# A change to a kernel

A Trainium2 kernel in raw Bass. Each change is traced through the code before it is run; then its result is given, and at the end why.

## The inputs

From the reference program:

~~~python
D_MODEL = 1024
BATCH = 1
SEQ = 256
DEPTH = 2
DEC_BATCH = 8
DEC_SEQ = 1
PAST_LEN = 2048
PAGE_SIZE = 128
N_RET_LAYERS = (DEPTH + 1) // 2
N_HG_LAYERS = DEPTH // 2
RET_HEADS = 4
RET_DK = D_MODEL // RET_HEADS
RET_DV = 2 * D_MODEL // RET_HEADS
RET_QK = RET_HEADS * RET_DK
RET_V = RET_HEADS * RET_DV
HG_EXPAND = 128
HG_HEADS = D_MODEL // HG_EXPAND
HG_DK = HG_EXPAND
HG_DV = D_MODEL // HG_HEADS
HG_W = HG_HEADS * HG_DK
D_FF = 2816
N_EXPERTS = 8
TOP_K = 2
D_FF_EXPERT = 3584
CHUNK = 64
ROPE_THETA = 10000.0
NORM_EPS = 1e-6
GN_EPS = 1e-5
kernel_name = "retnet_hgrn2_hybrid_moe_step"
F32 = jnp.float32
_drawn_inputs = setup_inputs
def setup_inputs(seed: int = 0) -> dict:
    key = jax.random.key(seed)
    ks = jax.random.split(key, 24)
    nrm = lambda k, shape, s: jax.random.normal(k, shape, F32) * s
    d = D_MODEL
    return {
        "x_prompt": nrm(ks[0], (BATCH, SEQ, d), 1.0),
        "x_sample": nrm(ks[1], (DEC_BATCH, DEC_SEQ, d), 1.0),
        "state_retention": nrm(ks[2], (N_RET_LAYERS, DEC_BATCH, RET_HEADS, RET_DK, RET_DV), 0.1),
        "state_hgrn": nrm(ks[3], (N_HG_LAYERS, DEC_BATCH, HG_HEADS, HG_DK, HG_DV), 0.5),
        "norm_mix_g": 1.0 + nrm(ks[4], (DEPTH, d), 0.02),
        "norm_ffn_g": 1.0 + nrm(ks[5], (DEPTH, d), 0.02),
        "final_norm_g": 1.0 + nrm(ks[6], (d,), 0.02),
        "ret_w_in": nrm(ks[7], (N_RET_LAYERS, d, 2 * RET_QK + 2 * RET_V), d ** -0.5),
        "ret_gn_g": 1.0 + nrm(ks[8], (N_RET_LAYERS, RET_V), 0.02),
        "ret_w_out": nrm(ks[9], (N_RET_LAYERS, RET_V, d), RET_V ** -0.5),
        "hg_w_in": nrm(ks[10], (N_HG_LAYERS, d, 4 * HG_W), d ** -0.5),
        "hg_lb_param": 1.0 + nrm(ks[11], (DEPTH, HG_W), 0.1),
        "hg_norm_g": 1.0 + nrm(ks[12], (N_HG_LAYERS, HG_HEADS * HG_DV), 0.02),
        "hg_w_out": nrm(ks[13], (N_HG_LAYERS, HG_HEADS * HG_DV, d), (HG_HEADS * HG_DV) ** -0.5),
        "ffn_w_gate": nrm(ks[14], (N_RET_LAYERS, d, D_FF), d ** -0.5),
        "ffn_w_up": nrm(ks[15], (N_RET_LAYERS, d, D_FF), d ** -0.5),
        "ffn_w_down": nrm(ks[16], (N_RET_LAYERS, D_FF, d), D_FF ** -0.5),
        "moe_router": nrm(ks[17], (N_HG_LAYERS, d, N_EXPERTS), d ** -0.5),
        "moe_w_gate": nrm(ks[18], (N_HG_LAYERS, N_EXPERTS, d, D_FF_EXPERT), d ** -0.5),
        "moe_w_up": nrm(ks[19], (N_HG_LAYERS, N_EXPERTS, d, D_FF_EXPERT), d ** -0.5),
        "moe_w_down": nrm(ks[20], (N_HG_LAYERS, N_EXPERTS, D_FF_EXPERT, d), D_FF_EXPERT ** -0.5),
    }
def setup_inputs(seed=0):
    import zlib
    import numpy as np
    out = dict(_drawn_inputs(seed))
    spreads = {}
    factors = {}
    for name, (base, spread) in spreads.items():
        noise = np.random.default_rng([zlib.crc32(name.encode()), seed]).standard_normal(out[name].shape)
        drawn = base * np.exp(spread * noise) if base else spread * noise
        out[name] = __import__('jax').numpy.asarray(drawn.astype(out[name].dtype))
    for name, factor in factors.items():
        out[name] = (out[name] * factor).astype(out[name].dtype)
    return out
~~~

## The kernel

This version passes the check below. Parts that the changes do not touch are left out, as marked.

~~~python
from contextlib import ExitStack
import numpy as np
import concourse.bass as bass
from concourse import mybir
ALU = mybir.AluOpType
ACT = mybir.ActivationFunctionType
F32 = mybir.dt.float32
F32R = mybir.dt.float32r
I32 = mybir.dt.int32
U32 = mybir.dt.uint32
AX = mybir.AxisListType
P = 128
D = 1024
KD = D // P
NP_ = 256
NS = 8
NT = NP_ + NS
# ... lines 18 to 32 left out
HI_SLOT = 4
MOE_SLOT = (0, 3, 5, 6, 1, 2, 4, RING)
MRING = len(MOE_SLOT)
FPL = 4
UNITS = 6
TG = C // 32
HALF = FE // 2
GW = HALF // 4
HB = HALF // P
EXPERT = tuple((kind, h, z) for h in range(2) for kind in ("g", "u") for z in range(4)) + \
    tuple(("d", h, z) for h in range(2) for z in range(4))
EP = len(EXPERT)
# ... lines 45 to 51 stand in the diff
    _at += _w
NCONST = _at
FIRST = CONST["cos"][0]
def constants():
    c = np.zeros((P, NCONST), np.float32)
    def put(name, v):
        a, b = CONST[name]
        c[:v.shape[0], a:b] = v.reshape(v.shape[0], -1)
    f = np.float32
    half = RDK // 2
    inv = np.power(f(10000.0), -np.arange(half, dtype=f) / f(half)).astype(f)
    pos = np.concatenate([np.arange(NP_), PAST + np.zeros(NS)]).astype(f)
    ang = (pos[None, :] * inv[:, None]).astype(f)
    put("cos", np.cos(ang))
    put("sin", np.sin(ang))
    lg = np.log1p(-np.exp2(-5.0 - np.arange(RH)))
    s, t = np.arange(P)[:, None], np.arange(P)[None, :]
    scale = RDK ** -0.5
    dm = np.zeros((P, RH, 2, P))
    for h in range(RH):
        dm[:, h, 0] = np.where(t >= s, np.exp(np.maximum(t - s, 0) * lg[h]), 0.0) * scale
        dm[:, h, 1] = np.exp((t + P - s) * lg[h]) * scale
    put("dmask", dm.astype(f))
    do = np.zeros((P, 2, RH))
    for st in range(2):
        for h in range(RH):
            do[:, st, h] = np.exp((NP_ - 1 - st * P - np.arange(P)) * lg[h]) * scale
    put("dout", do.astype(f))
    sel = np.zeros((P, NS), f)
    for b in range(NS):
        for k in range(2):
# ... lines 83 to 89 stand in the diff
    put("col_hg", np.broadcast_to(np.eye(2, 32) / P, (P, 2, 32)).astype(f))
    hs = np.zeros((P, NS), f)
    rs = np.zeros((P, 8, P), f)
    for j in range(8):
        hs[32 * (j % 4) + j // 4, j] = 1
        rs[32 * (j % 4) + j // 4, j] = 1
    put("hsel", hs)
    put("rowsel", rs)
    put("ltri", (s < t).astype(f))
    put("slot", np.broadcast_to(np.arange(1, C + 1), (P, C)).astype(f))
    put("exp8", np.broadcast_to(np.arange(8), (P, 8)).astype(f))
    va = np.ones((P, 3), f)
    va[NS:, 2] = 0
    put("valid", va)
    put("reset", np.broadcast_to((np.arange(NP_) % CHUNK != 0), (P, NP_)).astype(f))
    lv = np.zeros((P, 7, P), f)
# ... lines 106 to 108 left out
    put("lvl", lv)
    put("place", 1 + np.arange(P) % 32)
    put("eps", np.broadcast_to(np.array([NEPS, GEPS]), (P, 2)).astype(f))
    return c
GAMMA = [float(np.float32(1.0 - 2.0 ** (-5 - h))) for h in range(RH)]
# ... lines 114 to 124 left out
    return [h for h in range(RH) if TURN_TILE[h] == t]
HG_STEP = (0, 1, 2, 3, 5, 6, 8, 9, 10, 11)
HG_LEVEL = (None, 8, 7, 0, 1, 2, 3, 4, 5, 6)
HG_TILE = [("hi", i) for i in range(8)] + [("hg", i) for i in range(8)]
HUNITS = 3
def products_after(t):
    return [p for p in range(len(HG_STEP)) if HG_STEP[p] == t]
def fills():
    order = []
    add = order.append
    for j in range(4):
# ... lines 136 to 141 stand in the diff
        nonlocal n
        add(((kind, i), n % 4))
        n += 1
    m = 0
    def ret_tile(kind, i):
        nonlocal m
        add(((kind, i), m % 3))
        m += 1
    def retention_fills(t):
        h, j = min(t // 8, RH), t % 8 if t < 8 * RH else t - 8 * RH
        ret_tile(*(("qk", QK_TILES[h][j]) if h < RH and j < 4 else ("v", 4 * h + j - 4) if h < RH else ("g", j)))
# ... lines 153 to 168 left out
                add((("orow", p // 4), 3))
            for u in (2 * p, 2 * p + 1):
                add((("vb", u), 6 + u % 2))
        for g in turns_after(t):
            add((("sot", g), 5))
    for t in range(8 * RH + 16):
        retention_fills(t)
    for h in range(RH):
        add((("mu", h), (4, 5, 7, 6)[h]))
    add((("var", 0), 4))
    for h in range(RH):
# ... lines 180 to 191 stand in the diff
    for i in range(8):
        tile("hq", i)
    for t in range(16):
        add((HG_TILE[t], t % 2))
        if 1 <= t <= 9:
            add((("itr", t - 1), (t - 1) % 2))
        if t == 10:
            add((("srow", 0), 0))
        if 1 <= t <= 8:
            add((("ib", 0, t - 1), 3))
            add((("ib", 1, t - 1), 2))
# ... lines 203 to 233 left out
def hybrid_step(nc, ins, outs):
    FILL, BANKS = fills()
    with ExitStack() as ctx:
        def sb(name, shape, dt=F32, scope=ctx):
            return scope.enter_context(nc.sbuf_tensor(name, shape, dt))
        def sem(name):
            return ctx.enter_context(nc.semaphore(name))
# ... lines 241 to 244 left out
        with ExitStack() as mixers:
            ring = sb("ring", [P, RING * PIECE], scope=mixers)
            x_mem = sb("xT", [P, KD * NT], scope=mixers)
            arena = sb("arena", [P, 14256], scope=mixers)
            h_mem = sb("hT", [P, KD * NT], scope=mixers)
            std = sb("std", [P, NT], scope=mixers)
            rstd = sb("rstd", [P, NT], scope=mixers)
        with ExitStack() as swiglu:
# ... lines 253 to 255 left out
            sb("xT_in_swiglu", [P, KD * NT], scope=swiglu)
            hid_lo_mem = sb("hidden_low", [P, 16 * NT], F32R, scope=swiglu)
            h_parts = sb("h_parts", [P, 2 * KD * NT], F32R, scope=swiglu)
            hid_hi_mem = sb("hidden_high", [P, FT * NT], F32R, scope=swiglu)
        with ExitStack() as projections:
            sb("ring_in_projections", [P, N_SLOT * PIECE], scope=projections)
            n_lo_mem = sb("normed_low", [P, KD * NT], F32R, scope=projections)
            sb("ring_rest_in_projections", [P, (RING - N_SLOT) * PIECE - KD * NT], scope=projections)
            sb("xT_in_projections", [P, KD * NT], scope=projections)
# ... lines 265 to 268 left out
            n_hi_mem = sb("normed_high", [P, KD * NT], F32R, scope=projections)
# ... lines 270 to 274 left out
        earena = sb("expert_arena", [P, 9776])
        ps = ctx.enter_context(nc.psum_tensor("ps", [P, 8, 512], F32))
        def piece(s):
            return ring[:, s * PIECE:(s + 1) * PIECE]
        def cc(name):
            a, b = CONST[name]
            return cst[:, a:b]
        ident, ones = cc("ident"), cc("ones")
        cos, sin = cc("cos"), cc("sin")
        dmask = cc("dmask").rearrange("p (h t) -> p h t", h=RH)
        dout = cc("dout").rearrange("p (s h) -> p s h", s=2)
        col_gn = cc("col_gn").rearrange("p (h m) -> p h m", h=2)
        col_hg = cc("col_hg").rearrange("p (h m) -> p h m", h=2)
        rowsel = cc("rowsel").rearrange("p (h m) -> p h m", h=8)
        lvl = cc("lvl").bitcast(I32).rearrange("p (l m) -> p l m", l=7)
        eps_n, eps_g = cc("eps")[:, 0:1], cc("eps")[:, 1:2]
        def part(tensor, a, *shape):
            n = int(np.prod(shape))
# ... lines 293 to 298 left out
        xT = part(x_mem, 0, KD, NT)
        hT = part(h_mem, 0, KD, NT)
        scratch = (HI_SLOT + 1) * PIECE
        n_hi = part(n_hi_mem, 0, KD, NT)
        n_lo = part(n_lo_mem, 0, KD, NT)
        o_hi = part(o_hi_mem, 0, 16, NT)
        o_lo = part(o_lo_mem, 0, 16, NT)
        oH_hi = part(o_hi_mem, 0, KD, NT)
        oH_lo = n_hi
        x_in = part(arena, 0, 3, D)
        vrow = part(arena, 3 * D, P)
# ... lines 310 to 322 left out
        spare = N_SLOT * PIECE + KD * NT
# ... lines 324 to 329 left out
        h_hi = part(h_parts, 0, KD, NT)
        h_lo = part(h_parts, KD * NT, KD, NT)
# ... lines 332 to 336 left out
        sq_at = [part(arena, 4224, KD, NT), hT, part(arena, 4224, KD, NT)]
        fw_hi = part(ring_lo[HI_SLOT], 0, FPL, D)
# ... lines 339 to 345 left out
        i_tok = part(arena, 10496, 2, D)
# ... lines 347 to 352 left out
        zeros = part(ring, scratch + 7168, 1, D)
# ... lines 354 to 365 left out
        x_tok = part(earena, 0, 3, D)
        h_tok = part(earena, 3072, 3, D)
# ... lines 368 to 370 left out
        y_out = part(cst, CONST["ones"][0], TG, 512)
# ... lines 372 to 375 left out
        xe = part(xe_mem, 0, KD, C)
        g_group = part(hide_mem, 384, 1, 256)
        hide = [part(hide_mem, h * HB * C, HB, C) for h in range(2)]
        squares_at = [h_tok[:, 0, :], xe_mem[:, 0:D], hide_mem[:, 0:D]]
# ... lines 380 to 408 left out
        oab = part(earena, RB + 184, 2, 3, 8)
        mm_ = part(earena, RB + 232, 3, 8)
        rk = part(earena, RB + 256, 4, 8)
        r1 = part(earena, RB + 288, 2, 3, 8)
        va = part(earena, RB + 336, 2, 3)
        vt = part(earena, RB + 344, 2, 3)
        rowf = part(earena, RB + 352, 2, 3)
        rowi = earena[:, RB + 360:RB + 366].bitcast(U32).rearrange("p (a b) -> p a b", a=2)
        red3 = part(earena, RB + 484, 3)
        fsum = part(earena, RB + 488, 3)
        frs = part(earena, RB + 492, 3)
# ... lines 420 to 425 stand in the diff
        s_rot = sem("rotation_loaded")
        s_c2 = sem("further_constants_loaded")
        pad_zero = sem("q_pad_cleared")
        q_pad_ok = sem("q_pad_ready")
        k_smp_ok = sem("sample_k_ready")
        s_v = sem("vectors_loaded")
        bank_full = [sem(f"bank_full{b}") for b in range(8)]
        bank_free = [sem(f"bank_free{b}") for b in range(8)]
        arrived = [sem(f"piece_arrived{s}") for s in range(DRING)]
        moe_arrived = [sem(f"expert_piece_arrived{s}") for s in range(MRING)]
        lb_in = sem("bound_shifted")
# ... lines 437 to 516 left out
        def bank(name, parts=P):
            return ps[0:parts, FILL[name][0], :]
        def filled(eng, name):
            b, k = FILL[name]
            eng.wait_ge(bank_full[b], k + 1)
        def frees(ins, name):
            ins.then_inc(bank_free[FILL[name][0]], 1)
        def freed(eng, name):
            b, k = FILL[name]
            eng.wait_ge(bank_free[b], k + 1)
# ... lines 527 to 574 left out
        F0 = len(blocks)
# ... lines 576 to 612 left out
        def block_closes(n):
            return blocks[n][7] + blocks[n][8] == DEPTH.get(blocks[n][0][0], KD)
# ... lines 615 to 621 left out
        def moe_source(e, kind, h, z):
            if kind == "d":
                rows = ins["moe_w_down"][0][bass.ds(e, 1), HALF * h:HALF * h + HALF, :]
                return rows.rearrange("e (p j) n -> p e (j n)", p=P)[:, :, PIECE * z:PIECE * z + D * moe_blocks(kind, z)]
            w = moe_g if kind == "g" else moe_u
            return w[:, bass.ds(e, 1), 2 * z:2 * z + 2, HALF * h:HALF * h + HALF]
        def moe_dest(kind, t, z):
            if kind == "d":
                return moe_piece(t)[:, 0:D * moe_blocks(kind, z)].rearrange("p (e n) -> p e n", e=1)
# ... lines 631 to 719 left out
        def _(pool):
# ... lines 721 to 748 left out
            pool.dma_start(y_scr[:, :].rearrange("(t p) d -> p t d", p=P),
                           zeros.to_broadcast([P, nz, D])).then_inc(zero_stored, 16)
# ... lines 751 to 786 left out
        def _(act):
# ... lines 788 to 792 left out
                act.wait_ge(act_step, steps[0])
            act.dma_start(x_in[:, 0:2, :], ins["x_prompt"][0].rearrange("(t p) d -> p t d", p=P)).then_inc(s_x, 16)
            act.dma_start(x_in[0:NS, 2, :], ins["x_sample"].rearrange("b s d -> (b s) d")).then_inc(s_x, 16)
            act.dma_start(cst[:, 0:FIRST], ins["consts"][:, 0:FIRST]).then_inc(s_c, 16)
            for src, r, n in ((ins["norm_mix_g"].rearrange("l (k p) -> (l k) p", p=P), VEC["mix"], 16),
                              (ins["norm_ffn_g"].rearrange("l (k p) -> (l k) p", p=P), VEC["ffn"], 16),
                              (ins["ret_gn_g"].rearrange("l (k p) -> (l k) p", p=P), VEC["gn"], 16),
                              (ins["hg_norm_g"].rearrange("l (k p) -> (l k) p", p=P), VEC["hgn"], 8),
                              (ins["hg_lb_param"].rearrange("l (k p) -> (l k) p", p=P), VEC["lb"], 16)):
                act.dma_start(vrow[r:r + n, :], src).then_inc(s_v, 16)
            def gain_high(n, hi, k):
                A.activation(hi[:, k, :], xT[:, k, :], ACT.Copy, scale=vec[:, GAIN[n] + k:GAIN[n] + k + 1])\
# ... lines 805 to 810 stand in the diff
            def high_part(n):
                if blocks[n][1] == ("rwq", 0) and blocks[n][2] == 0:
                    act.wait_ge(first_arrived, 16)
                else:
                    act.wait_ge(arrived[where[blocks[n][1]]], need[blocks[n][1]])
                if n >= FPL:
                    consumed(act, n - FPL)
                A.copy(block_hi(n), block_raw(n)).then_inc(fw_hi_ok, 1)
            def ahead(name):
                for n in blocks_of(name):
                    if n + FPL < NB:
                        high_part(n + FPL)
            act.wait_ge(s_c, 16)
            for j in (2, 3):
                filled(act, ("xt", j))
                frees(A.copy(xT[:, 4 * (j % 2):4 * (j % 2) + 4, P:2 * P],
                             bank(("xt", j)).rearrange("p (a t) -> p a t", a=4)), ("xt", j))
                for i in (0, 4, 5, 2) if j == 2 else (1, 3):
                    freed(act, ("xt", i))
                if j == 3:
                    high_part(0)
                for k in range(4 * (j % 2), 4 * (j % 2) + 4):
                    gain_high(0, n_hi, k)
            for c in range(4):
                square(0, c)
            for n in range(1, FPL):
# ... lines 837 to 842 stand in the diff
                    i = 4 * h + j - 4
                    ahead(("v", i))
                else:
                    ahead(("g", j))
                    freed(act, ("g", j))
                    A.activation(gT[:, j, :], gT[:, j, :], ACT.Silu).then_inc(g_silu, 1)
                if t == 0:
                    root(0)
                g = h - 1
                if h and j == 1:
                    act.wait_ge(s_c2, 16)
                    filled(act, ("kdt", g))
# ... lines 855 to 860 left out
                if h and j in (2, 3):
                    z = j - 2
                    filled(act, ("o", g, z))
                    frees(A.copy(oT[:, 4 * g + 2 * z:4 * g + 2 * z + 2, 0:NP_],
                                 bank(("o", g, z)).rearrange("p (a t) -> p a t", a=2)), ("o", g, z))
                if h and j == 4:
                    act.wait_ge(s_store, 16 * g) if g else None
                    for z in range(2):
                        filled(act, ("st", g, z))
                        frees(A.copy(s_out[:, 512 * z:512 * z + 512], bank(("st", g, z))), ("st", g, z))
                    freed(act, ("st", g, 1))
                    act.dma_start(ret_pout[g], s_out.rearrange("p (k e) -> p k e", k=2)).then_inc(s_store, 16)
                for p_ in pairs_after(t):
                    hd = p_ // 4
                    if p_ % 4 == 3:
# ... lines 876 to 878 left out
                        frees(A.copy(o_rows, bank(("orow", hd))), ("orow", hd))
# ... lines 880 to 894 left out
                    A.activation(sqg[0], oT[:, 4 * h:4 * h + 4, :], ACT.Square).then_inc(sq_ok, 1)
            filled(act, ("var", 0))
            frees(A.activation(std[:, :], bank(("var", 0))[:, 0:NT], ACT.Sqrt, bias=eps_g), ("var", 0))
            for h in range(RH):
                freed(act, ("rs", h))
                A.copy(o_hi[:, 4 * h:4 * h + 4, :], oT[:, 4 * h:4 * h + 4, :]).then_inc(o_hi_ok, 1)
            for i in range(8):
                ahead(("wo", i))
                freed(act, ("wo", i))
                gain_high(1, h_hi, i)
                if i % 2:
# ... lines 906 to 911 stand in the diff
                if kind == "fg":
                    freed(act, ("fg", i))
                    A.activation(sg[:, i % 2, :], sg[:, i % 2, :], ACT.Silu).then_inc(gs_ok, 1)
                if kind == "fu":
                    act.wait_ge(hid_full, i + 1)
                    A.copy(hid_hi[:, i, :], hid[:, i % 2, :]).then_inc(hid_hi_ok, 1)
                if kind == "fd" and block_closes(n) and i == 2:
                    act.wait_ge(lb_in, 1)
                    A.activation(lbt[:, 1:3, :], lbt[:, 1:3, :], ACT.Exp).then_inc(lb_exp, 1)
                if kind == "fd" and block_closes(n):
                    freed(act, ("fd", i))
                    gain_high(2, n_hi, i)
# ... lines 924 to 929 stand in the diff
                freed(act, ("hf", h))
                A.activation(hf[:, h, :], hf[:, h, :], ACT.Sigmoid).then_inc(f_sig, 1)
            act.wait_ge(f_ok, 8)
            A.activation(hf[:, :, 0:NP_], hf[:, :, 0:NP_], ACT.Ln).then_inc(logf_ok, 1)
            def exponential(p):
                act.wait_ge(lev_sub, p)
                A.activation(lev[p % 2], lev[p % 2], ACT.Exp).then_inc(lev_exp, 1)
            def take(p):
                if p == 1:
                    act.wait_ge(zero_stored, 16)
                    for j in range(4):
                        filled(act, ("kt", j))
                        frees(A.copy(kd_tok[:, 4 * j:4 * j + 4, :],
                                     bank(("kt", j)).rearrange("p (a t) -> p a t", a=4)), ("kt", j))
                if p == 2:
                    for j in range(2):
                        filled(act, ("cr", j))
                        frees(A.copy(cross[:, 4 * j:4 * j + 4, :],
                                     bank(("cr", j)).rearrange("p (a t) -> p a t", a=4)), ("cr", j))
                if p >= 7:
# ... lines 950 to 952 left out
                    for j in range(4):
                        filled(act, ("lv", l, j))
                        for z in range(0, P, 2 * m):
                            i = A.copy(att[z:z + m, 2 * j:2 * j + 2, :, z + m:z + 2 * m].rearrange("p h a t -> p (h a) t"),
# ... lines 957 to 965 left out
            for t in range(16):
# ... lines 967 to 969 left out
                if 1 <= t <= 9:
                    filled(act, ("itr", t - 1))
                    o = bank(("itr", t - 1))
                    if t <= 8:
                        d = A.copy(i_tok[:, :, P * t - P:P * t], o[:, 0:256].rearrange("p (a e) -> p a e", a=2))
                    if t >= 2:
                        d = A.copy(s_rows[:, t - 2, :], o[:, 256:384])
                    frees(d, ("itr", t - 1))
                if t == 11:
                    filled(act, ("srow", 0))
                    frees(A.copy(oH[:, :, NP_:NT], bank(("srow", 0))[:, 0:64].rearrange("p (h b) -> p h b", h=8)), ("srow", 0))
# ... lines 981 to 997 left out
                if t == 12:
                    for j in range(4):
                        filled(act, ("ho", j))
                        frees(A.copy(oH[:, 2 * j:2 * j + 2, 0:NP_], bank(("ho", j)).rearrange("p (a t) -> p a t", a=2)),
# ... lines 1002 to 1007 left out
                if t == 13:
                    for j in range(2):
                        filled(act, ("hs", j))
                        frees(A.copy(hs_out[:, 4 * j:4 * j + 4, :], bank(("hs", j)).rearrange("p (a t) -> p a t", a=4)),
# ... lines 1012 to 1018 left out
            for h in range(HH):
                freed(act, ("hrs", h))
                A.copy(oH_hi[:, h, :], oH[:, h, :]).then_inc(o_hi_ok, 1)
# ... lines 1022 to 1028 left out
            def x_rows(q):
                for t in range(3):
                    m = P if t < 2 else NS
                    frees(A.copy(x_tok[0:m, t, 512 * q:512 * q + 512], bank(("tok", t, q), m)), ("tok", t, q))
# ... lines 1033 to 1040 left out
            for t in range(3):
                m = P if t < 2 else NS
                A.activation(std_tok[0:m, t:t + 1], sq_tok[0:m, 1, t:t + 1], ACT.Sqrt, bias=sq_bias[0:m, t:t + 1],
                             scale=1.0 / D).then_inc(std_tok_ok, 1)
# ... lines 1045 to 1052 left out
            with act.Fori(0, rounds) as r:
                for e in range(NE):
# ... lines 1055 to 1058 left out
                    for q in range(2):
                        A.copy(y_out[64 * q:64 * q + 32], ps[64 * q + 32:64 * q + 64, b:b + TG, :]).then_inc(y_half_ok, 1)
# ... lines 1061 to 1064 left out
                    for h in range(2):
# ... lines 1066 to 1068 left out
                        A.activation(act_g, ps[:, b:b + TG, 0:GW], ACT.Silu).then_inc(gate_ok, 1)
            A.activation(red3[:, 0:1], eps_n, ACT.Sqrt)
            act.wait_ge(w_used, rounds * (NE * EP) + 1)
            for t in range(TG):
                A.copy(y_hi[:, t, :], ps[:, moe_bank(NE - 1, 4) + t, :]).then_inc(last_hi_ok, 1)
            for t in range(3):
# ... lines 1075 to 1078 left out
                A.activation(fsum[0:m, t:t + 1], fsum[0:m, t:t + 1], ACT.Sqrt, bias=eps_n[0:m], scale=1.0 / D)\
# ... lines 1080 to 1088 left out
        def _(dve):
# ... lines 1090 to 1126 left out
            def row_scale(n):
                freed(dve, ("ms", n))
                link(V.reciprocal(rstd[:, :], std[:, :]))
# ... lines 1130 to 1139 left out
            for c in range(2):
                for i in ((0, 2, 4, 5), (1, 3))[c]:
                    freed(dve, ("xt", i))
                for k in range(4 * c, 4 * c + 4):
                    gain_low(0, n_hi, n_lo, k)
# ... lines 1145 to 1270 left out
            V.reciprocal(rstd[:, :], std[:, :]).then_inc(r8_ok, 1)
# ... lines 1272 to 1281 left out
            for i in range(9):
# ... lines 1283 to 1286 left out
                if i:
                    freed(dve, ("wo", i - 1))
                    gain_low(1, h_hi, h_lo, i - 1)
# ... lines 1290 to 1292 left out
            for n in range(F0, F1):
                kind, i = blocks[n][0]
                if n == F0:
# ... lines 1296 to 1307 left out
                if n != F0:
# ... lines 1309 to 1313 left out
                if kind == "fd" and block_closes(n):
                    freed(dve, ("fd", i))
                    gain_low(2, n_hi, n_lo, i)
# ... lines 1317 to 1336 left out
            def sums():
                dve.wait_ge(logf_ok, 1)
                for h in range(HH):
                    i = V.tensor_tensor_scan(bcum[:, h, :], cc("reset"), hf[:, h, 0:NP_], 0.0, ALU.mult, ALU.add)
# ... lines 1341 to 1389 left out
            def choose(l):
                if l:
                    freed(dve, ("lv", l - 1, 3))
                for j in range(4):
# ... lines 1394 to 1396 left out
                    if l == 0:
                        i = V.tensor_tensor(dst, src, ident.unsqueeze(1).to_broadcast([P, 4, P]), ALU.mult)
# ... lines 1399 to 1480 left out
            for i in range(8):
# ... lines 1482 to 1484 left out
                if i == 6:
                    dve.wait_ge(sq_tok_ok, 3)
                    V.tensor_scalar(sq_bias[:, 0:2], sq_tok[:, 0, 0:2], 1.0 / D, NEPS, ALU.mult, ALU.add)
                    V.tensor_scalar(sq_bias[0:NS, 2:3], sq_tok[0:NS, 0, 2:3], 1.0 / D, NEPS, ALU.mult, ALU.add)\
# ... lines 1489 to 1503 left out
            experts = cc("exp8").unsqueeze(1).to_broadcast([P, 3, 8])
# ... lines 1505 to 1528 left out
            for t in range(3):
                m = P if t < 2 else NS
                i = V.tensor_scalar(gsel[0:m, t, :], cc("slot")[0:m], reff[0:m, t:t + 1], rstd_tok[0:m, t:t + 1],
# ... lines 1532 to 1555 left out
            def turn_rows(rows):
                V.transpose(xe.rearrange("p k (t s) -> p t k s", t=TG), rows.rearrange("p t (f b) -> p t b f", b=KD))\
# ... lines 1558 to 1575 left out
            with dve.Fori(0, rounds) as r:
                for e in range(NE):
                    i = r * NE + e
                    b = moe_bank(e - 1, 4)
                    for q in range(2):
                        z = slice(64 * q, 64 * q + 32)
                        dve.wait_ge(y_half_ok, i * 2 + (q + 1))
                        V.tensor_tensor(y_out[z], ps[z, b:b + TG, :], y_out[z], ALU.add).then_inc(y_ok, 1)
                    for h in range(2):
# ... lines 1585 to 1587 left out
                        V.tensor_tensor(act_g, act_g, ps[:, b:b + TG, 0:GW], ALU.mult).then_inc(mult_ok, 1)
# ... lines 1589 to 1593 left out
                    if e == 0:
                        dve.wait_ge(last_pos_full, r + 1)
                        for t in range(TG):
                            V.tensor_scalar(last_sel[:, t, :], ps[:, POS_BANK, 0:NT], 32.0 * t, cc("place"),
# ... lines 1598 to 1604 left out
            def late(t):
                m = P if t < 2 else NS
                dve.wait_ge(last_full, t + 1)
                V.scalar_tensor_tensor(out=yf[0:m, t, :].rearrange("p (a n) -> p a n", a=2),
                                       in0=ps[0:m, last_bank[t]:last_bank[t] + 2, :], scalar=w_slot[0:m, t:t + 1],
# ... lines 1610 to 1619 left out
            for t in range(TG):
                dve.wait_ge(last_hi_ok, t + 1)
                V.tensor_tensor(y_lo[:, t, :], ps[:, moe_bank(NE - 1, 4) + t, :], y_hi[:, t, :].bitcast(F32), ALU.subtract)\
# ... lines 1623 to 1628 left out
        def _(pe):
            def claim(name):
                b, k = FILL[name]
                if k:
                    pe.wait_ge(bank_free[b], k)
            def close(ins, name):
                ins.then_inc(bank_full[FILL[name][0]], 1)
            def keep_busy(last, *columns):
                freed(pe, last)
                for n in columns:
                    mm(bank(last)[:, 0:n], ident, cst[:, 0:n])
            def mm(out, lhsT, rhs, first=True, last=True):
                return nc.tensor.matmul(out, lhsT, rhs, start=first, stop=last)
            pe.wait_ge(s_c, 16)
            pe.wait_ge(s_x, 32)
            def turn_x(j):
                claim(("xt", j))
                for a in range(4):
                    k = 4 * (j % 2) + a
                    i = nc.tensor.transpose(bank(("xt", j))[:, P * a:P * a + P], x_in[:, j // 2, P * k:P * k + P], ident)
                close(i, ("xt", j))
            turn_x(0)
            turn_x(2)
            for k in range(KD):
                i = nc.tensor.transpose(bank(("xt", 4))[:, NS * k:NS * k + NS], x_in[0:NS, 2, P * k:P * k + P],
                                        ident[0:NS, 0:NS])
            close(i, ("xt", 4))
            pe.wait_ge(s_v, 80)
# ... lines 1657 to 1670 stand in the diff
                    claim(name)
                pe.wait_ge(fw_hi_ok, n + 1)
                for k in range(k0, k1):
                    kk = base + k
                    if ready:
# ... lines 1676 to 1681 stand in the diff
                if block_closes(n):
                    close(i, name)
                else:
                    i.then_inc(fw_used, 1)
            def normed(n_norm):
# ... lines 1687 to 1693 stand in the diff
                o = bank(dst)
                for a in range(2):
                    i = nc.tensor.transpose(o[:, P * a:P * a + P], kind[:, P * a:P * a + P], ident)
                if samples:
                    i = nc.tensor.transpose(o[0:NS, 256:384], kind[:, NP_:NT], ident)
                close(i, dst)
            def scores(h):
                pe.wait_ge(qk_ready, 2 * (h + 1))
                claim(("sc", h))
                s = bank(("sc", h))
                for k in range(2):
                    mm(s[:, 0:256], kT[:, 2 * h + k, 0:P], qT[:, 2 * h + k, 0:256], k == 0, k == 1)
                for k in range(2):
                    i = mm(s[:, 256:384], kT[:, 2 * h + k, P:256], qT[:, 2 * h + k, P:256], k == 0, k == 1)
                close(i, ("sc", h))
            def k_rows(h):
                claim(("kdt", h))
                for st in range(2):
                    for k in range(2):
                        i = nc.tensor.transpose(bank(("kdt", h))[:, 256 * st + P * k:256 * st + P * k + P],
                                                kT[:, 2 * h + k, P * st:P * st + P], ident)
                close(i, ("kdt", h))
            def attend(h, j):
# ... lines 1717 to 1720 left out
                claim(("o", h, j))
                for e in range(2):
                    a = 512 * h + 256 * j + P * e
                    o = bank(("o", h, j))[:, 256 * e:256 * e + 256]
                    mm(o, v_tok[:, 0, a:a + P], prob[:, 0:256], True, False)
                    i = mm(o[:, P:256], v_tok[:, 1, a:a + P], prob[:, 256:384], False, True)
                close(i, ("o", h, j))
            def states(h):
                freed(pe, ("kdt", h))
                for j in range(2):
                    claim(("st", h, j))
                    for st in range(2):
                        i = mm(bank(("st", h, j)), kdec[:, st, P * j:P * j + P], v_tok[:, st, 512 * h:512 * h + 512],
                               st == 0, st == 1)
                    close(i, ("st", h, j))
            def sample_kq(h):
                pe.wait_ge(k_smp_ok, h + 1)
                pe.wait_ge(s_c2, 16)
                claim(("kq", h))
                for k in range(2):
                    i = mm(bank(("kq", h))[:, 0:NS], ones, kq_smp[:, k, :], k == 0, k == 1)
                close(i, ("kq", h))
            def sample_pair(p_):
                h, r = p_ // 4, p_ % 4
                if r == 0:
                    pe.wait_ge(q_pad_ok, h + 1)
                    claim(("orow", h))
                for c in range(2):
                    u = 2 * p_ + c
                    pe.wait_ge(unit_s[u % UNITS], 16 * (u // UNITS + 1))
                    for k in range(2):
                        a, z = 128 * (2 * k + c) + 31 * r, 32 * (2 * c + k)
                        q = q_pad[:, h % 2, :, :].rearrange("p a b -> p (a b)")[:, a:a + 32]
                        i = mm(ps[z:z + 32, FILL[("orow", h)][0], :], q, unit[:, u % UNITS, 512 * k:512 * k + 512],
                               r == 0, r == 3)
                if r == 3:
                    close(i, ("orow", h))
# ... lines 1758 to 1760 left out
                for c in range(2):
                    u = 2 * p_ + c
                    claim(("vb", u))
                    for e in range(4):
                        col = v_smp[:, 4 * h + e, 2 * r + c:2 * r + c + 1].to_broadcast([P, P])
                        i = nc.tensor.transpose(bank(("vb", u))[:, P * e:P * e + P], col, ident)
                    close(i, ("vb", u))
            def sample_turn(h):
                freed(pe, ("orow", h))
                claim(("sot", h))
                for e in range(4):
                    o = bank(("sot", h))[:, NS * e:NS * e + NS]
                    i = mm(o, o_rows[:, P * e:P * e + P], cc("osel"))
                close(i, ("sot", h))
            for t in range(8 * RH + 16):
                h, j = min(t // 8, RH), t % 8 if t < 8 * RH else t - 8 * RH
                if h < RH and j < 4:
                    project(("qk", QK_TILES[h][j]), 0 if t == 0 else None)
                    if t == 0:
                        mean_square(0)
# ... lines 1781 to 1805 left out
            for h in range(RH):
                freed(pe, ("o", h, 0))
                freed(pe, ("o", h, 1))
                claim(("mu", h))
                for e in range(4):
                    i = mm(bank(("mu", h))[:, 0:NT], cc("mean_gn"), oT[:, 4 * h + e, :], e == 0, e == 3)
                close(i, ("mu", h))
            claim(("var", 0))
            for h in range(RH):
                pe.wait_ge(sq_ok, h + 1)
                for e in range(4):
                    i = mm(ps[32 * h:32 * h + 32, FILL[("var", 0)][0], 0:NT], col_gn[:, 0, :], square_of(h, e), e == 0, e == 3)
                if h < 2:
                    i.then_inc(sq_summed, 1)
            close(i, ("var", 0))
            keep_busy(("orow", 3), 512, 512)
            pe.wait_ge(r8_ok, 1)
            for h in range(RH):
                claim(("rs", h))
                close(mm(bank(("rs", h))[:, 0:NT], rowsel[:, h, :], rstd[:, :]), ("rs", h))
            keep_busy(("orow", 3), 384)
            for i in range(8):
                for n in blocks_of(("wo", i)):
                    product(n, o_hi, o_lo, (lambda k: pe.wait_ge(o_ok, k // 4 + 1)) if i == 0 else None)
            for n in range(F0, F1):
                kind, i = blocks[n][0]
                if kind == "fd":
                    product(n, hid_hi, hid_lo, (lambda k: pe.wait_ge(hid_ok, k + 1)) if i == 0 else None)
# ... lines 1834 to 1842 stand in the diff
                    if a + i == 0:
                        mean_square(2)
            def rows_of_i(t):
                h = t - 1
                if t <= 8:
                    freed(pe, ("hi", h))
                claim(("itr", h))
                o = bank(("itr", h))
                if t <= 8:
                    for a in range(2):
                        i = nc.tensor.transpose(o[:, P * a:P * a + P], itmp[:, h % 2, P * a:P * a + P], ident)
                if h:
# ... lines 1855 to 1857 left out
                    for b in range(NS):
                        c, a = b % 4, 32 * b - b // 4
                        i = mm(ps[32 * c:32 * c + 32, FILL[("itr", h)][0], 256:384], q[:, a:a + 32],
                               hunit[(h - 1) % HUNITS][:, b, :], b < 4, b >= 4)
                close(i, ("itr", h))
            def sample_rows():
                freed(pe, ("itr", 8))
                claim(("srow", 0))
                for h in range(HH):
                    i = mm(bank(("srow", 0))[:, NS * h:NS * h + NS], s_rows[:, h, :], cc("hsel"))
                close(i, ("srow", 0))
            def spread_i(h):
                for z in range(2):
                    claim(("ib", z, h))
                    for a in range(4):
                        col = itmp[:, h % 2, NP_ + 4 * z + a:NP_ + 4 * z + a + 1].to_broadcast([P, P])
                        i = nc.tensor.transpose(bank(("ib", z, h))[:, P * a:P * a + P], col, ident)
                    close(i, ("ib", z, h))
            def attention_product(p):
# ... lines 1877 to 1882 left out
                if p == 1:
                    L = lev[1].rearrange("p (n t) -> p n t", t=P)
                    for j in range(4):
                        claim(("kt", j))
                        for a in range(4):
                            i = nc.tensor.transpose(bank(("kt", j))[:, P * a:P * a + P], L[:, 4 * j + a, :], ident)
                        close(i, ("kt", j))
                elif p == 2:
                    for j in range(2):
                        claim(("cr", j))
                        for a in range(4):
                            h = 4 * j + a
                            i = mm(bank(("cr", j))[:, P * a:P * a + P], L[:, h, 0:P], L[:, h, P:256])
                        close(i, ("cr", j))
                else:
                    for j in range(4):
                        name = ("lv", max(p - 2, 0), j)
                        claim(name)
                        for a in range(4):
# ... lines 1902 to 1906 left out
                            i = mm(bank(name)[:, P * a:P * a + P], x, y)
                        close(i, name)
            def state_product():
                for j in range(4):
                    freed(pe, ("kt", j))
                for j in range(2):
                    claim(("hs", j))
                    for a in range(4):
                        h = 4 * j + a
                        for st in range(2):
                            i = mm(bank(("hs", j))[:, P * a:P * a + P], kd_tok[:, 2 * h + st, :],
                                   i_tok[:, st, P * h:P * h + P], st == 0, st == 1)
                    close(i, ("hs", j))
            def head_outputs():
# ... lines 1921 to 1926 left out
                for j in range(4):
                    claim(("ho", j))
                    for a in range(2):
# ... lines 1930 to 1932 left out
                        mm(o[:, 0:P], i0, att[:, h, 0, :])
                        mm(o[:, P:256], i0, cross[:, h, :], True, False)
                        i = mm(o[:, P:256], i1, att[:, h, 1, :], False, True)
                    close(i, ("ho", j))
            def head_squares():
                claim(("hvar", 0))
                for h in range(HH):
                    pe.wait_ge(sq_ok, RH + 1 + h // 4)
                    c = h % 4
                    i = mm(ps[32 * c:32 * c + 32, FILL[("hvar", 0)][0], 0:NT], col_hg[:, h // 4, :], osq[:, h, :], h < 4, h >= 4)
                close(i, ("hvar", 0))
# ... lines 1944 to 1959 left out
            for h in range(HH):
                claim(("hrs", h))
                close(mm(bank(("hrs", h))[:, 0:NT], rowsel[:, h, :], rstd8), ("hrs", h))
            def finished(k):
                freed(pe, ("hw", k))
                if not k:
                    pe.wait_ge(rt_ok, 1)
                    claim(("lg", 0))
                i = mm(bank(("lg", 0), 32)[:, 0:NT], w_pad[:, k, :], xT[:, k, :], k == 0, k == 7)
                if k == 7:
                    close(i, ("lg", 0))
                for t in range(3):
                    m = P if t < 2 else NS
                    name = ("tok", t, k // 4)
                    if k % 4 == 0:
                        claim(name)
                    i = nc.tensor.transpose(bank(name)[0:m, P * (k % 4):P * (k % 4) + P], xT[:, k, P * t:P * t + m], ident)
                    if k % 4 == 3:
                        close(i, name)
            for i in range(8):
                for n in blocks_of(("hw", i)):
                    product(n, oH_hi, oH_lo, (lambda k: pe.wait_ge(o_ok, RH + k + 1)) if i == 0 else None)
# ... lines 1982 to 1985 left out
            claim(("lgt", 0))
            for t in range(3):
                m = P if t < 2 else NS
                i = nc.tensor.transpose(bank(("lgt", 0), m)[:, 8 * t:8 * t + 8], lg_row[:, P * t:P * t + m], ident[0:8, 0:8])
            close(i, ("lgt", 0))
            keep_busy(("hw", 5), 512, 512)
            pe.wait_ge(mask_ok, 1)
            claim(("rk", 0))
            for t in range(4):
                for s in range(min(t + 1, 3)):
                    m = P if s < 2 else NS
                    i = mm(bank(("rk", 0))[:, 8 * t:8 * t + 8], (cc("ltri") if s == t else ones)[0:m, :], mm_[0:m, s, :],
                           s == 0, s == min(t, 2))
            close(i, ("rk", 0))
# ... lines 2000 to 2006 left out
            for t in range(TG):
                q = t // 2
                if t % 2 == 0:
                    claim(("first", q))
                for s in range(3):
                    m = P if s < 2 else NS
                    for c in range(4):
                        j = mm(bank(("first", q))[32 * c:32 * c + 32, 256 * (t % 2):256 * (t % 2) + 256],
                               gsel[0:m, s, 32 * t:32 * t + 32], x_tok[0:m, s, 256 * c:256 * c + 256], s == 0, s == 2)
                if t in (1, 2):
                    close(j, ("first", q))
# ... lines 2018 to 2022 left out
            with pe.Fori(0, rounds) as r:
                for e in range(NE):
                    n = r * NE + e
                    def rows_times(t, kind, h, z):
                        b = moe_bank(e, 2 * h + (kind == "u"))
                        for k in range(2 * z, 2 * z + 2):
                            w = moe_piece(t)[:, HALF * (k % 2):HALF * (k % 2) + HALF]
                            for g in range(TG):
                                for c in range(4):
                                    i = mm(ps[32 * c:32 * c + 32, b + g, 0:GW], xe[:, k, 32 * g:32 * g + 32],
                                           w[:, GW * c:GW * c + GW], k == 0, k == KD - 1)
                        return i
                    def hidden_times(t, h, z):
                        b = moe_bank(e, 4)
                        for k in range(4 * z, 4 * z + moe_blocks("d", z), 2):
                            for g in range(TG):
                                for c in range(4):
                                    a = k + c % 2
                                    w = moe_piece(t)[:, D * (a % 4) + 512 * (c // 2):D * (a % 4) + 512 * (c // 2) + 512]
                                    i = mm(ps[32 * c:32 * c + 32, b + g, :], hide[h][:, a, 32 * g:32 * g + 32], w,
                                           h == 0 and k == 0, h == 1 and k == HB - 2)
                        return i
                    for t, (kind, h, z) in enumerate(EXPERT):
# ... lines 2046 to 2061 left out
                        if e == 0 and t == 2 * GROUP_PIECES - 1:
                            pe.wait_ge(last_pos_ok, 1)
                            pe.wait_ge(last_sel_ok, r * TG + 1)
                            for s in range(3):
                                m = P if s < 2 else NS
                                i = mm(ps[:, POS_BANK, P * s:P * s + m], pos_wide[0:m, s, :], ident[0:m, 0:m])
                            i.then_inc(last_pos_full, 1)
            pe.wait_ge(mult_ok, last * 2 + 3)
            mm(ps[0:32, last_bank[2], 0:1], ident[:, 0:32], ident[:, 0:1])
            pe.wait_ge(last_sel_ok, rounds * TG + 1)
            mm(ps[0:32, last_bank[2], 0:1], ident[:, 0:32], ident[:, 0:1])
            for s, y in ((0, y_hi), (1, y_hi), (0, y_lo), (1, y_lo), (2, y_hi), (2, y_lo)):
                m = P if s < 2 else NS
                for t in range(TG):
                    pe.wait_ge(last_hi_ok if y is y_hi else last_lo_ok, t + 1)
                    for q in range(2):
                        z = slice(64 * q, 64 * q + 64)
                        i = mm(ps[0:m, last_bank[s] + q, :], last_sel[z, t, P * s:P * s + m], y[z, t, :],
                               y is y_hi and t == 0, y is y_lo and t == TG - 1)
                if y is y_lo:
# ... lines 2082 to 2085 left out
OUTPUTS = [("y_p", (1, NP_, D)), ("y_s", (NS, 1, D)), ("ret_p", (1, 1, RH, RDK, RDV)),
           ("ret_s", (1, NS, RH, RDK, RDV)), ("hg_p", (1, 1, HH, P, P)), ("hg_s", (1, NS, HH, P, P))]
def kernel(**inputs):
# ... lines 2089 to 2091 left out
    arrays = {name: np.ascontiguousarray(inputs[name]) for name in INPUTS}
    arrays["consts"] = constants()
    ins = {n: nc.dram_tensor("in_" + n, a.shape, mybir.dt.from_np(a.dtype), kind="ExternalInput").ap()
# ... lines 2095 to 2099 left out
~~~

## The check

Each version is built for the chip and then run in the instruction-level simulator with its race detector on. The run must end, and the outputs must be finite and agree with the reference within bounds. A version can fail by a data race, a semaphore race, a deadlock, NaN or inf, wrong values, a read of memory that it has not written, or a refusal by the build. The simulator fills memory that was never written with NaN and refuses most reads of bytes that still belong to an earlier tile. The race detector takes semaphore waits and drains, with what follows from them, as order. Queue order serves between TensorE's matmuls and transposes, except in the row-tile case below; on another engine it does not order a compute instruction's write after an earlier compute instruction's read, whatever the distance. It also counts as data races, when nothing orders them, two engines on one PSUM bank and 32-partition quadrant, reads included; two matmuls from different row tiles of one tiling mode into one bank and quadrant; and two Pool instructions in which different Q7 cores both read or both write the same 16 partitions, the cores being counted from each operand's start partition. A wait on an engine's compute instruction covers its earlier compute instructions. Most reads of SBUF or PSUM bytes last written under another tensor's name are refused, padding included.

## Change 1, to the kernel above

~~~diff
--- before.py
+++ after.py
@@ -45,7 +45,7 @@
 GROUP_PIECES = 4
 CONST = {}
 _at = 0
-for _n, _w in (("ident", P), ("mean_d", P), ("eps", 2),
+for _n, _w in (("ident", P), ("all_ones", P), ("col_d", 32), ("eps", 2),
                ("cos", NT), ("sin", NT), ("dmask", RH * 256), ("dout", 2 * RH), ("osel", NS), ("mean_gn", P), ("ones", P), ("col_gn", 64), ("col_hg", 64), ("hsel", NS), ("rowsel", 8 * P),
                ("ltri", P), ("slot", C), ("exp8", 8), ("valid", 3), ("reset", NP_), ("lvl", 7 * P), ("place", 1)):
     CONST[_n] = (_at, _at + _w)
@@ -83,7 +83,8 @@
             sel[32 * (2 * (b % 2) + k) + b // 2, b] = 1
     put("osel", sel)
     put("ident", np.eye(P, dtype=f))
-    put("mean_d", np.full((P, P), 1.0 / D, f))
+    put("all_ones", np.ones((P, P), f))
+    put("col_d", np.broadcast_to(np.eye(1, 32) / D, (P, 1, 32)).astype(f))
     put("mean_gn", np.full((P, P), 1.0 / RDV, f))
     put("ones", np.ones((P, P), f))
     put("col_gn", np.broadcast_to(np.eye(2, 32) / RDV, (P, 2, 32)).astype(f))
@@ -136,6 +137,7 @@
         add((("xt", j), 4 + j))
     add((("xt", 4), 0))
     add((("xt", 5), 1))
+    add((("mp", 0), 7))
     add((("ms", 0), 7))
     n = 0
     def tile(kind, i):
@@ -180,12 +182,14 @@
         add((("rs", h), (5, 6, 7, 4)[h]))
     for i in range(8):
         tile("wo", i)
+    add((("mp", 1), 7))
     add((("ms", 1), 7))
     for i in range(FT):
         tile("fg", i)
         tile("fu", i)
     for i in range(8):
         tile("fd", i)
+    add((("mp", 2), 7))
     add((("ms", 2), 7))
     for i in range(8):
         tile("hf", i)
@@ -420,6 +424,7 @@
         ya = part(ring, MOE_SLOT[0] * PIECE, 3, D)
         yb = part(ring, MOE_SLOT[1] * PIECE, 3, D)
         yf = x_tok
+        part_ms = earena[:, 0:NT]
         y_scr = nc.dram_tensor("y_scr", (YROWS, D), F32)
         s_x = sem("tokens_loaded")
         s_c = sem("constants_loaded")
@@ -805,6 +810,9 @@
                     .then_inc(h_hi_ok, 1)
             def square(n, c):
                 A.activation(sq_at[n][:, 2 * c:2 * c + 2, :], xT[:, 2 * c:2 * c + 2, :], ACT.Square).then_inc(squares, 1)
+            def sum_parts(n):
+                filled(act, ("mp", n))
+                frees(A.copy(part_ms, bank(("mp", n))[:, 0:NT]), ("mp", n))
             def root(n):
                 filled(act, ("ms", n))
                 frees(A.activation(std[:, :], bank(("ms", n))[:, 0:NT], ACT.Sqrt, bias=eps_n), ("ms", n))
@@ -837,6 +845,8 @@
                 high_part(n)
             for t in range(8 * RH + 16):
                 h, j = min(t // 8, RH), t % 8 if t < 8 * RH else t - 8 * RH
+                if t == 0:
+                    sum_parts(0)
                 if h < RH and j < 4:
                     ahead(("qk", QK_TILES[h][j]))
                 elif h < RH:
@@ -906,6 +916,8 @@
                     square(1, i // 2)
             for n in range(F0, F1):
                 kind, i = blocks[n][0]
+                if n == F0:
+                    sum_parts(1)
                 high_part(n + FPL)
                 if n == F0:
                     root(1)
@@ -924,6 +936,8 @@
                     if i % 2:
                         square(2, i // 2)
             for h in range(HH):
+                if h == 0:
+                    sum_parts(2)
                 ahead(("hf", h))
                 if h == 0:
                     root(2)
@@ -1657,14 +1671,19 @@
             close(nc.tensor.transpose(bank(("xt", 5))[:, 0:NVEC], vrow[0:NVEC, :], ident[0:NVEC, 0:NVEC]), ("xt", 5))
             turn_x(1)
             turn_x(3)
-            def mean_square(n):
-                claim(("ms", n))
+            def mean_square_parts(n):
+                claim(("mp", n))
                 for k in range(KD):
                     if k % 2 == 0:
                         pe.wait_ge(squares, 4 * n + k // 2 + 1)
-                    i = mm(bank(("ms", n))[:, 0:NT], cc("mean_d"), sq_at[n][:, k, :], k == 0, k == KD - 1)
-                close(i, ("ms", n))
-            def product(n, x_hi, x_lo, ready=None):
+                    c = k % 4
+                    i = mm(ps[32 * c:32 * c + 32, FILL[("mp", n)][0], 0:NT], cc("col_d"), sq_at[n][:, k, :], k < 4, k >= 4)
+                close(i, ("mp", n))
+            def mean_square(n):
+                freed(pe, ("mp", n))
+                claim(("ms", n))
+                close(mm(bank(("ms", n))[:, 0:NT], cc("all_ones"), part_ms), ("ms", n))
+            def product(n, x_hi, x_lo, ready=None, between=None):
                 name, _, _, _, _, _, k0, k1, base = blocks[n]
                 o = bank(name)[:, 0:NT]
                 if k0 + base == 0:
@@ -1676,6 +1695,8 @@
                         ready(kk)
                     mm(o, block_hi(n)[:, k - k0, :], x_hi[:, kk, :], kk == 0, False)
                     mm(o, block_hi(n)[:, k - k0, :], x_lo(kk) if x_lo is hid_lo else x_lo[:, kk, :], False, False)
+                if between:
+                    between()
                 pe.wait_ge(fw_lo_ok, n + 1)
                 for k in range(k0, k1):
                     i = mm(o, block_lo(n)[:, k - k0, :], x_hi[:, base + k, :], False, block_closes(n) and k == k1 - 1)
@@ -1687,7 +1708,10 @@
                 return lambda k: pe.wait_ge(h_ready, 8 * n_norm + k + 1)
             def project(name, n_norm=None):
                 for n in blocks_of(name):
-                    product(n, n_hi, n_lo, None if n_norm is None else normed(n_norm))
+                    if n_norm is None:
+                        product(n, n_hi, n_lo)
+                    else:
+                        product(n, n_hi, n_lo, normed(n_norm), lambda: mean_square_parts(n_norm))
             def to_tokens(kind, src, dst, samples=True):
                 freed(pe, src)
                 claim(dst)
@@ -1834,9 +1858,11 @@
                 else:
                     if n == F0:
                         keep_busy(("rs", 1), 512, 384)
-                    product(n, h_hi, h_lo, normed(1) if n == F0 else None)
                     if n == F0:
+                        product(n, h_hi, h_lo, normed(1), lambda: mean_square_parts(1))
                         mean_square(1)
+                    else:
+                        product(n, h_hi, h_lo)
             for a, kind in enumerate(("hf", "hq")):
                 for i in range(8):
                     project((kind, i), 2 if a + i == 0 else None)
~~~

### Trace

1. The hunks, in order.
- Constants: `mean_d` (128 columns) becomes `all_ones` (128) plus `col_d` (32). FIRST moves from 258 to 290.
- `put`: `all_ones` is all 1. `col_d` is `np.eye(1, 32) / D`, so column 0 is 1/1024 and the rest 0.
- `fills`: `("mp", n)` enters bank 7 before `("ms", n)`, for n = 0, 1, 2.
- Buffer: `part_ms = earena[:, 0:NT]`, 264 words at the start of `expert_arena`.
- ACT: `sum_parts(n)` waits on bank 7, copies it to `part_ms` and frees it. It is called at t == 0, at n == F0 and at h == 0 of `hf`.
- PE: `mean_square_parts` runs 8 matmuls into four quadrants of bank 7. `mean_square` runs one matmul of `all_ones` with `part_ms`.
- PE: `product` gains `between`, and `project` and the F0 call pass it.

2. Is the arithmetic right? For k = 0, c = 0, start is true and stop false. For k = 3, c = 3, start is true. For k = 4, c = 0, start is false and stop true. For k = 7, c = 3. Each quadrant has one start and one add. The Trainium skill's PSUM page says that the clear covers the bank on the written quadrants only, so c = 1 leaves quadrant 0 alone. Rows 0, 32, 64 and 96 hold partial means and the other 28 of each quadrant hold 0. `all_ones` sums the 128 rows to the full mean on every partition. No division is lost, and all 128 rows of `part_ms` are written before the read.

3. Does the first constants load cover the new ones? `cst[:, 0:FIRST]` is now 0:290: ident 0:128, all_ones 128:256, col_d 256:288, eps 288:290. PE waits on `s_c` at 16 before its first transpose. Covered. The growth is 32 words, or 128 bytes, and the full SBUF total cannot be formed.

4. Do the bank counts balance? Let `mp` be fill K of bank 7 and `ms` fill K+1. PE claims `mp` by bank_free >= K, and closes it to bank_full K+1. ACT's `filled` waits for K+1, and its copy brings bank_free to K+1. `freed(pe, mp)` waits for K+1, as does the claim of `ms`. `root` waits for bank_full K+2. The tests for opening and closing a bank in `product` are unchanged, and `between` waits on `squares` and, for its claim of `mp`, on bank 7.

5. Can ACT and PE block each other? At t == 0 ACT has issued all four squares before `sum_parts(0)`. At F0, `square(1, 3)` is issued at i = 7, before `sum_parts(1)`, and `high_part(F0)` belongs to FPL iterations earlier. PE needs `fw_hi_ok`, h_ready and squares for `mp`, none behind `sum_parts(1)`. For n = 2 the last square follows at i = 7 of `fd`. No cycle appears in the printed lines. Could `between` run twice for one name? `fw_hi` has slots of D = 1024 words, which is 8 blocks of 128, so a tile of KD = 8 is apparently one block. The block list is left out, so this rests on that size.

6. Is the matmul legal? Both operands are F32 in SBUF. Output partition starts are 0, 32, 64 and 96, matching column tiles, and K is 128 throughout, so no second row tile exists. ACT reads PSUM and writes SBUF, which is legal.

7. Where does `earena` lie? Sizes in words: a down piece begins at `PIECE * z` with four blocks of D, so PIECE = 4096. MOE_SLOT names slots 0 to 6 and RING, so RING = 7 and the ring is 28672. The mixers scope then has xT 2112, arena 14256, hT 2112, std 264 and rstd 264, for 47680 in all. cst is 4662. The Trainium skill's SBUF page gives about 208 KiB per partition, or 53248 words. What is left is less than 906, far below the 9776 of `expert_arena`. It is allocated after the mixers scope has closed, so it must lie over mixers memory.

8. Which part? It is the last SBUF tensor before `ps`. Lines 270 to 274 are left out. The expert phase needs the ring, one slot more (4096), `xe_mem` (at least D = 1024, by `xe_mem[:, 0:D]`) and `hide_mem` (2 * 14 * 96 = 2688). If they stand before it, it begins about 7808 after the ring, at arena offset 7808 - 2112 = 5696. The memory end caps that offset below 7950.

9. Who is alive there? In the swiglu scope, after the ring come xT, then `hidden_low` 4224, `h_parts` 4224 and `hidden_high` 22 * 264 = 5808. These sum to 14256, exactly the arena. `h_parts` is therefore arena offsets 4224 to 8448, with `h_hi` at 4224 to 6336. `part_ms` at 5696 to 5960 falls in `h_hi`, in k = 5 and 6. Anywhere up to 7950 it still falls in `h_hi` or `h_lo`.

10. At n = 0, is that harmful? `sq_at[0]` is arena 4224 to 6336, which contains those bytes. The copy follows the `mp` close, so after every square is read. The projections are scaled by rstd, which follows the `ms` matmul that reads `part_ms`. Harmless on the printed lines. At n = 2 the squares are in the same place with the same order.

11. At n = 1? `product(n, h_hi, h_lo, normed(1), ...)` reads `h_hi` in the high loop and then runs the `mp` matmuls. Their close lets ACT run `A.copy(part_ms, ...)`. PE continues with `mm(o, block_lo(n)[:, k - k0, :], x_hi[:, base + k, :], ...)` for k = 0 to 7, reading `h_hi` at k = 5 and 6. The only wait there is `fw_lo_ok`, which says nothing of the copy; `freed(pe, ("mp", 1))` comes after those reads. ACT waits for bank_full only, which is incremented before them. Write and read are unordered. Later `fg` and `fu` products read `h_hi` again, now under `h_parts` over bytes written as `expert_arena`: a refused read, or garbage.

12. Weighing. Counts, banks and arithmetic close. The fault is the place of `part_ms` over `h_parts` at the second norm. First met is the unordered ACT write against PE's low loop of block F0; the refused read is next, possibly at the same matmul. The unseen allocation lines 270 to 274 are the remaining doubt. The forecast is a data race.

Verdict before the run: it fails with a data race (chance of passing: 24 in 100).

### Result

The version read memory that it had not written, or went out of bounds.

~~~text
RuntimeError: Attempt to read data for sbuf tensor h_parts (id: 21) accessed memory that's potentially conflicting with
  - expert_arena (line 242, 
~~~

## Trying a fix

Step 11 found it: `part_ms` lies in `earena`, so `sum_parts(1)` writes as `expert_arena` over `h_parts` (id 21), which is still read. Line 242 belongs to `expert_arena`; the rest is cut. A repair needs bytes free from copy to matmul: `std`, which `root` overwrites afterwards.

~~~diff
--- before.py
+++ after.py
@@ -425,5 +425,5 @@
         yb = part(ring, MOE_SLOT[1] * PIECE, 3, D)
         yf = x_tok
-        part_ms = earena[:, 0:NT]
+        part_ms = std[:, :]
         y_scr = nc.dram_tensor("y_scr", (YROWS, D), F32)
         s_x = sem("tokens_loaded")
~~~

`std` has the needed 264 words and no new space is taken. Its earlier reader is ordered before the copy: `r8_ok` at n = 1, the chain through `h_ready` at n = 2. `root(n)` waits for the `ms` close, so it overwrites `std` only after the matmul has read it. DVE reads after `root`. The left-out uses of `std` and a fault hidden in the later phases are the remaining risk. Chance of passing: 89 in 100.

The patched version passed the check.

The run confirms that the message is gone with `part_ms` on `std` (the patched version was not run on a chip). The patch takes the copy out of `expert_arena` at all three norms; the fault itself arose at the second. It keeps the rest of the change and adds no wait. That `h_ready` orders the earlier reader of `std` before the copy at n = 2 rests partly on left-out increments.

## Why change 1 failed

The deciding rule is the check's: most reads of SBUF or PSUM bytes last written under another tensor's name are refused, and the matmul reads of `h_parts` are among them. Before the change no printed line wrote `earena` while `h_parts` was still to be read; `root(n)` took the mean from bank 7 straight into `std`.

A chip would be harmed too (not run): by the code the partial means replace part of the normed input of the gate and up products, giving wrong values.

The trace in hindsight. Steps 9 and 11 reached the cause; step 12 ranked it wrongly. It put "the unordered ACT write against PE's low loop of block F0" first.

That race needs the overlap to be in `h_hi`, because the low loop reads only `x_hi`. Step 9 itself allowed offsets up to 7950, and `h_lo` begins at arena offset 6336. Step 11 used k = 5 and 6, which rest on step 8's assumed neighbours before `expert_arena`.

The refused read does not need that offset. `mean_square(1)` has `freed(pe, ("mp", n))`, so every later product is ordered after the copy, and together its `x_hi` and `x_lo` matmuls read both halves of `h_parts`. Wherever the 264 words lie in that tensor, such a read comes on every schedule. Step 11 mentioned these reads as "Later", and step 12 let them follow a race that is only possible.

Step 2 also miscounted: a quadrant has 32 rows and one of them holds a partial mean, so the other 31 hold 0, not 28. Its sum over 128 rows is unaffected.

The patched version has neither fault, since its copy does not touch `h_parts`.

To carry over. When a change puts scratch in a tensor laid over an earlier scope, list which tensors under those bytes are still read after the write without first being written again under their own names. If such reads come on every schedule, rank the refused read above a race that needs one particular offset.
